# A change to a kernel

A Trainium2 kernel in Tile for eight cores. Each change is traced through the code before it is run; then its result is given, and at the end why.

## The reference

~~~python
import jax, jax.numpy as jnp
from jax import lax
import numpy as np
D_MODEL = 1024
BATCH = 1
SEQ = 1024
DEPTH = 1
GLA_HEADS = 4
GLA_V = D_MODEL // 2
GLA_DV = GLA_V // GLA_HEADS
GLA_DK = GLA_DV // 2
GLA_QK = GLA_HEADS * GLA_DK
GLA_GATE_RANK = 16
GLA_GATE_NORMALIZER = 16.0
HGRN_HEADS = 4
HGRN_V = D_MODEL - GLA_V
HGRN_DV = HGRN_V // HGRN_HEADS
HGRN_DK = 128
HGRN_K = HGRN_HEADS * HGRN_DK
MIX_WIDTH = GLA_V + HGRN_V
CHUNK = 64
D_FF = 4 * D_MODEL
N_MOD = 6
EPS = 1e-6
IN_SPLITS = (GLA_QK, GLA_QK, GLA_V, GLA_GATE_RANK, GLA_V,
             HGRN_K, HGRN_K, HGRN_V, HGRN_V)
IN_WIDTH = sum(IN_SPLITS)
IN_OFFSETS = [int(o) for o in np.cumsum(IN_SPLITS)[:-1]]
kernel_name = "hymba_style_gla_hgrn2_adaln_layer"
def rms_norm(x, gain=None):
    xf = x.astype(jnp.float32)
    y = xf * lax.rsqrt(jnp.mean(xf * xf, axis=-1, keepdims=True) + EPS)
    if gain is not None:
        y = y * gain.astype(jnp.float32)
    return y.astype(x.dtype)
def modulate(h, shift, scale):
    return h * (1.0 + scale[:, None, :]) + shift[:, None, :]
def split_heads(t, n_heads):
    b, s, w = t.shape
    return t.reshape(b, s, n_heads, w // n_heads).transpose(0, 2, 1, 3)
def merge_heads(t):
    b, h, s, d = t.shape
    return t.transpose(0, 2, 1, 3).reshape(b, s, h * d)
def chunk_gated_linear_attention(q, k, v, log_a, chunk):
    b, h, s, dk = q.shape
    dv = v.shape[-1]
    n = s // chunk
    q = q.reshape(b, h, n, chunk, dk)
    k = k.reshape(b, h, n, chunk, dk)
    v = v.reshape(b, h, n, chunk, dv)
    cum = jnp.cumsum(log_a.reshape(b, h, n, chunk, dk), axis=3)
    cum_mid = cum[:, :, :, chunk // 2 - 1:chunk // 2, :]
    cum_last = cum[:, :, :, chunk - 1:chunk, :]
    q_rel = q * jnp.exp(cum - cum_mid)
    k_rel = k * jnp.exp(cum_mid - cum)
    causal = jnp.tril(jnp.ones((chunk, chunk), dtype=bool))
    scores = jnp.where(causal, jnp.einsum('bhncd,bhnsd->bhncs', q_rel, k_rel), 0.0)
    o_intra = jnp.einsum('bhncs,bhnse->bhnce', scores, v)
    k_to_end = k * jnp.exp(cum_last - cum)
    chunk_update = jnp.einsum('bhncd,bhnce->bhnde', k_to_end, v)
    chunk_decay = jnp.exp(cum_last[:, :, :, 0, :])
    def step(state, inp):
        decay, update = inp
        return decay[..., None] * state + update, state
    state0 = jnp.zeros((b, h, dk, dv), dtype=q.dtype)
    _, states_prev = lax.scan(step, state0,
                              (jnp.moveaxis(chunk_decay, 2, 0), jnp.moveaxis(chunk_update, 2, 0)))
    states_prev = jnp.moveaxis(states_prev, 0, 2)
    o_inter = jnp.einsum('bhncd,bhnde->bhnce', q * jnp.exp(cum), states_prev)
    return (o_intra + o_inter).reshape(b, h, s, dv)
def hybrid_mixer(h, layer, w_in, gla_gate_w2, gla_gate_b2, gla_norm_g,
                 hgrn_lb_logits, hgrn_norm_g, w_out):
    f32 = jnp.float32
    proj = h @ w_in
    gq, gk, gv, g_lr, g_gate, hq, hf, hi, h_gate = jnp.split(proj, IN_OFFSETS, axis=-1)
    gate_logits = (g_lr @ gla_gate_w2 + gla_gate_b2).astype(f32)
    log_a_gla = jax.nn.log_sigmoid(gate_logits) / GLA_GATE_NORMALIZER
    o_gla = chunk_gated_linear_attention(
        split_heads(gq.astype(f32), GLA_HEADS) * (GLA_DK ** -0.5),
        split_heads(gk.astype(f32), GLA_HEADS),
        split_heads(gv.astype(f32), GLA_HEADS),
        split_heads(log_a_gla, GLA_HEADS), CHUNK)
    o_gla = merge_heads(rms_norm(o_gla, gla_norm_g)).astype(h.dtype) * jax.nn.silu(g_gate)
    lb = jnp.cumsum(jax.nn.softmax(hgrn_lb_logits.astype(f32), axis=0), axis=0)[layer]
    forget = lb + (1.0 - lb) * jax.nn.sigmoid(hf.astype(f32))
    o_hgrn = chunk_gated_linear_attention(
        split_heads(jax.nn.silu(hq.astype(f32)), HGRN_HEADS),
        split_heads(1.0 - forget, HGRN_HEADS),
        split_heads(hi.astype(f32), HGRN_HEADS),
        split_heads(jnp.log(forget), HGRN_HEADS), CHUNK)
    o_hgrn = merge_heads(rms_norm(o_hgrn, hgrn_norm_g)).astype(h.dtype) * jax.nn.silu(h_gate)
    return jnp.concatenate([o_gla, o_hgrn], axis=-1) @ w_out
def setup_float32(seed: int = 0) -> dict:
    key = jax.random.key(0)
    ks = jax.random.split(key, 14)
    nrm = jax.random.normal
    f32 = jnp.float32
    return {
        "x": nrm(ks[0], (BATCH, SEQ, D_MODEL), f32),
        "c": nrm(ks[1], (BATCH, D_MODEL), f32),
        "w_ada": nrm(ks[2], (DEPTH, D_MODEL, N_MOD * D_MODEL), f32) * (D_MODEL ** -0.5),
        "b_ada": nrm(ks[3], (DEPTH, N_MOD * D_MODEL), f32) * 0.02,
        "w_in": nrm(ks[4], (DEPTH, D_MODEL, IN_WIDTH), f32) * (D_MODEL ** -0.5),
        "gla_gate_w2": nrm(ks[5], (DEPTH, GLA_GATE_RANK, GLA_QK), f32) * (GLA_GATE_RANK ** -0.5),
        "gla_gate_b2": nrm(ks[6], (DEPTH, GLA_QK), f32) * 0.02,
        "gla_norm_g": 1.0 + 0.02 * nrm(ks[7], (DEPTH, GLA_DV), f32),
        "hgrn_lb_logits": nrm(ks[8], (DEPTH + 1, HGRN_K), f32) * 0.1,
        "hgrn_norm_g": 1.0 + 0.02 * nrm(ks[9], (DEPTH, HGRN_DV), f32),
        "w_out": nrm(ks[10], (DEPTH, MIX_WIDTH, D_MODEL), f32) * (MIX_WIDTH ** -0.5),
        "w_mlp1": nrm(ks[11], (DEPTH, D_MODEL, D_FF), f32) * (D_MODEL ** -0.5),
        "w_mlp2": nrm(ks[12], (DEPTH, D_FF, D_MODEL), f32) * (D_FF ** -0.5),
        "final_norm_g": 1.0 + 0.02 * nrm(ks[13], (D_MODEL,), f32),
    }
def reference_float32(x, c, w_ada, b_ada, w_in, gla_gate_w2, gla_gate_b2, gla_norm_g,
              hgrn_lb_logits, hgrn_norm_g, w_out, w_mlp1, w_mlp2, final_norm_g):
    cond = jax.nn.silu(c)
    for layer in range(DEPTH):
        mod = cond @ w_ada[layer] + b_ada[layer]
        shift1, scale1, gate1, shift2, scale2, gate2 = jnp.split(mod, N_MOD, axis=-1)
        h = modulate(rms_norm(x), shift1, scale1)
        y = hybrid_mixer(h, layer, w_in[layer], gla_gate_w2[layer], gla_gate_b2[layer],
                         gla_norm_g[layer], hgrn_lb_logits, hgrn_norm_g[layer], w_out[layer])
        x = x + gate1[:, None, :] * y
        h = modulate(rms_norm(x), shift2, scale2)
        y = jnp.square(jax.nn.relu(h @ w_mlp1[layer])) @ w_mlp2[layer]
        x = x + gate2[:, None, :] * y
    return rms_norm(x, final_norm_g)
_drawn_inputs = setup_float32
def setup_float32(seed=0):
    import zlib
    import numpy as np
    out = dict(_drawn_inputs(seed))
    spreads = {}
    factors = {'gla_gate_b2': 8.0,
     'gla_norm_g': 8.0,
     'hgrn_lb_logits': 8.0,
     'hgrn_norm_g': 8.0,
     'final_norm_g': 2.838}
    for name, (base, spread) in spreads.items():
        noise = np.random.default_rng([zlib.crc32(name.encode()), seed]).standard_normal(out[name].shape)
        drawn = base * np.exp(spread * noise) if base else spread * noise
        out[name] = __import__('jax').numpy.asarray(drawn.astype(out[name].dtype))
    for name, factor in factors.items():
        out[name] = (out[name] * factor).astype(out[name].dtype)
    return out
def setup_inputs():
    return {k: jnp.asarray(v).astype(jnp.bfloat16) for k, v in setup_float32(0).items()}
def reference(**inputs):
    out = reference_float32(**{k: v.astype(jnp.float32) for k, v in inputs.items()})
    return jax.tree.map(lambda v: v.astype(jnp.bfloat16), out)
~~~

## The kernel

This version passes the check below. Parts that the changes do not touch are left out, as marked.

~~~python
import ml_dtypes
import numpy as np
import concourse.bass as bass
import concourse.tile as tile
from concourse import mybir
from concourse.expressions import smax, smin
from concourse.libnrt import get_dma_mask_from_physical, logical_to_physical_core_id
from concourse.replica_groups import PhysicalAddress
from contextlib import ExitStack
F32 = mybir.dt.float32
BF16 = mybir.dt.bfloat16
ACT = mybir.ActivationFunctionType
ALU = mybir.AluOpType
AX = mybir.AxisListType
ENG = mybir.EngineType
ALL = ("core_a", "core_b", "hbm")
GROUPS = [list(range(8))]
EPS = 1e-6
def input_shard_spec():
    return {
        "c": (None, ALL),
        "w_ada": (None, ALL, None),
    }
def _core_table():
    tab = np.zeros((8, 128, 8), np.float32)
    for r in range(8):
        h = float(r >= 4)
        g = 1.0 - h
        tab[r, :, 0] = h
        tab[r, :, 1] = g
        tab[r, :, 3] = -h
        tab[r, :, 4] = np.log(1.0 if h else 0.25)
        tab[r, :, 6] = 1.0 if h else 1.0 / 16.0
        tab[r, :, 7] = -tab[r, :, 6]
    return tab
def kernel(tc, ins, outs):
# ... lines 37 to 44 left out
        mask_np[s, s % 64:] = 1.0
    cst_np = np.concatenate([np.eye(128, dtype=np.float32), mask_np], axis=1).astype(ml_dtypes.bfloat16)
    cst_d = nc.inline_tensor(cst_np, name="cst")
    pid = nc.partition_id(engines=[ENG.SP, ENG.Activation, ENG.Pool])
    mx = smax(pid - 4, 0)
    g = smin(smax(pid - 3, 0), 1)
    hd = pid - g * 4
    odd = pid % 2
    def at(v, hi):
        return nc.s_assert_within(v, 0, hi)
    with ExitStack() as st:
        per = st.enter_context(tc.tile_pool(name="per", bufs=1))
        psA = st.enter_context(tc.tile_pool(name="psA", bufs=1, space=bass.MemoryType.PSUM))
        early = per
        def bank(nm, tag, dt=F32):
            return psA.tile([128, 512 if dt == F32 else 1024], dt, name=nm, tag=tag)
        def ptile(sh, dt, nm, **kw):
            return per.tile(list(sh), dt, name=nm, **kw)
        mg0 = ptile([128, 8, 16], F32, "mg0")
        mg1 = ptile([128, 8, 32], F32, "mg1")
        mT = [ptile([128, 8, 64], BF16, f"mT{h}") for h in range(2)]
        h2x = [ptile([128, 2, 8, 64], BF16, f"h2x{h}") for h in range(2)]
        prx = [ptile([128, 8, 64], F32, f"prx{h}") for h in range(2)]
        xT = [[ptile([128, 8, 4, 64], BF16, f"xT{h}{b}") for b in range(2)] for h in range(2)]
        every = [ptile([128, 8, 512], BF16, f"every{h}") for h in range(2)]
        ones = ptile([128, 128], BF16, "ones")
        nc.vector.memset(ones[:], 1.0)
        nc.vector.memset(every[0][:], 0.0)
        nc.vector.memset(every[1][:, 0:2, :], 0.0)
        ms = ExitStack()
        ms.enter_context(tc.manual_schedule(engines={ENG.PE, ENG.Activation, ENG.DVE, ENG.SP, ENG.Pool}))
        tab = ptile([128, 8], F32, "tab")
        nc.gpsimd.dma_start(out=tab[:], in_=core_tab[bass.ds(pid, 1), :, :].rearrange("o p f -> (o p) f"))
        w2t = ptile([128, 128], BF16, "w2t")
        lrT = ptile([128, 8, 128], BF16, "lrT")
        b2t = ptile([1, 128], BF16, "b2t")
        nc.gpsimd.memset(w2t[:], 0.0)
        nc.gpsimd.memset(b2t[:], 0.0)
        nc.gpsimd.memset(lrT[:], 0.0)
        nc.gpsimd.dma_start(out=w2t[0:16, 0:64], in_=w2g[0, :, bass.ds(at(hd * 64, 192), 64)])
        nc.gpsimd.dma_start(out=b2t[:, 0:64], in_=b2g[:, bass.ds(at(hd * 64, 192), 64)])
        bada_t = ptile([48, 128], BF16, "bada_t")
        nc.gpsimd.dma_start(out=bada_t[:], in_=b_ada[0, :].rearrange("(j p) -> j p", p=128))
        cx = ExitStack()
        cc = cx.enter_context(tc.collective(
            replica_groups=GROUPS, shared_outs=[mg0[:], mg1[:], mT[0][:], mT[1][:], *(t[:] for p in xT for t in p),
                                               *(t[:, 1] for t in h2x), *(t[:] for t in prx), *(e[:] for e in every)], sems=14))
        big = []
        def after(i, j, why):
            tc.add_manual_dep(
                i.ins, j.ins.name,
                mybir.DependencyInfo(mybir.DependencyClass.Sync, mybir.DependencyReason.DATA), reason=why)
        def load(dst, src, depth=3):
            i = nc.sync.dma_start(out=dst, in_=src)
            big.append(i)
            if len(big) > depth:
                after(i, big[-1 - depth], "limit the loads in flight")
            return i
        def wcols(off, n):
            return w_in[0, :, bass.ds(at(off, 3600 - n), n)].rearrange("(k p) f -> p k f", p=128)
        xo = ptile([128, 1024], BF16, "xo")
        nc.sync.dma_start(out=xo[0:64, :], in_=x[0, bass.ds(at(pid * 64, 448), 64), :])
        nc.scalar.dma_start(out=xo[64:128, :], in_=x[0, bass.ds(at(pid * 64 + 512, 960), 64), :])
        c_t = ptile([128, 1], BF16, "c_t")
        nc.sync.dma_start(out=c_t[:], in_=c[0, :].rearrange("(p o) -> p o", o=1))
        wa0 = ptile([128, 2048], BF16, "wa0", tag="wa0")
        cst = ptile([128, 192], BF16, "cst")
        nc.sync.dma_start(out=cst[:], in_=cst_d[:, :])
        ident, mask = cst[:, 0:128], cst[:, 128:192]
        wlr = ptile([128, 8, 16], BF16, "wlr")
        nc.sync.dma_start(out=wlr[:], in_=w_in[0, :, 1024:1040].rearrange("(k p) f -> p k f", p=128))
        nc.sync.dma_start(out=wa0[:], in_=w_ada[0, :, 0:2048])
        wz = ptile([128, 8, 128], BF16, "wz")
        wq = ptile([128, 8, 128], BF16, "wq")
        wv = ptile([128, 8, 128], BF16, "wv")
        wg = ptile([128, 8, 128], BF16, "wg")
        nc.sync.dma_start(out=wz[:], in_=wcols(pid * 128 + 1552, 128))
        lbl = ptile([128, 2], BF16, "lbl")
        ng = ptile([128, 2], BF16, "ng")
        for i in range(2):
            nc.sync.dma_start(
                out=lbl[:, i:i + 1],
                in_=ins["hgrn_lb_logits"][i, bass.ds(at(hd * 128, 384), 128)].rearrange("(p o) -> p o", o=1))
        nc.sync.dma_start(out=ng[:, 0:1], in_=ins["gla_norm_g"][0, :].rearrange("(p o) -> p o", o=1))
        nc.sync.dma_start(out=ng[:, 1:2], in_=ins["hgrn_norm_g"][0, :].rearrange("(p o) -> p o", o=1))
        flagH, flagG = tab[:, 0:1], tab[:, 1:2]
        ones1 = ptile([1, 512], BF16, "ones1")
        nc.vector.memset(ones1[:], 1.0)
        epsc = ptile([128, 1], F32, "epsc")
        nc.vector.memset(epsc[:], EPS)
        scz = []
        for h in range(2):
# ... lines 137 to 146 left out
        nc.vector.tensor_tensor(xr[:], xs[:, 0:1], xs[:, 1:2], ALU.add)
        nc.scalar.activation(ct[:], c_t[:], ACT.Exp, scale=-1.0)
        nc.vector.tensor_scalar(ct[:], ct[:], 1.0, None, op0=ALU.add)
        nc.vector.reciprocal(ct[:], ct[:])
        cs = ptile([128, 1], BF16, "cs")
        nc.vector.tensor_tensor(cs[:], c_t[:], ct[:], ALU.mult)
        nc.scalar.activation(xr[:], xr[:], ACT.Ln, scale=1.0 / 1024, bias=epsc[:])
        nc.scalar.activation(xr[:], xr[:], ACT.Exp, scale=-0.5)
        xn = ptile([128, 1024], BF16, "xn")
        nc.vector.tensor_scalar(xn[:], xo[:], xr[:], None, op0=ALU.mult)
        def dummies(n):
            wm = bank(f"wm{len(warmed)}", "p2")
            warmed.append(n)
            for i in range(n):
                nc.tensor.matmul(wm[:, 0:128], ones[:], ones[:], start=True, stop=True)
        warmed = []
        dummies(40)
        pslr = bank("pslr", "p3", BF16)
        plv = pslr[:].rearrange("p (k c) -> p k c", k=8)
        for k in range(8):
            nc.tensor.transpose(plv[0:16, k, :], wlr[:, k, :], ident)
        nc.scalar.copy(lrT[0:16], plv[0:16])
        dummies(4)
        pst = bank("pst", "p0", BF16)
        ptv = pst[:].rearrange("p (k c) -> p k c", k=8)
        for k in range(8):
            nc.tensor.transpose(ptv[:, k, :], xn[:, k * 128:(k + 1) * 128], ident)
        xnT = [ptile([128, 8, 64], BF16, f"xnT{h}") for h in range(2)]
        nc.vector.tensor_copy(xnT[0][:], ptv[:, :, 0:64])
        psm = bank("psm", "p4")
        for j in range(16):
            nc.tensor.matmul(psm[:, j:j + 1], wa0[:, j * 128:(j + 1) * 128], cs[:], start=True, stop=True)
        mp0 = ptile([128, 16], F32, "mp0")
        mp_i = nc.vector.tensor_copy(mp0[:], psm[:, 0:16])
        nc.vector.tensor_scalar(w2t[:], w2t[:], flagG, None, op0=ALU.mult)
        inc = cc.remote_dma_broadcast_einops(mg0[:], mp0[:], remote_sem=cc.sems[0], repeat="R p f -> S p R f")
        cc.wait_inc(cc.sems[0], inc, acquire=[mg0[:]])
        def x_send(h):
            for b in range(2):
                inc = cc.remote_dma_broadcast_einops(
                    xT[h][b][:].rearrange("p r k c -> p r (k c)"), xnT[h][:, b * 4:b * 4 + 4, :].rearrange("p k c -> p (k c)"),
                    remote_sem=cc.sems[4 + 2 * h + b], repeat="R p f -> S p R f")
                cc.wait_inc(cc.sems[4 + 2 * h + b], inc, acquire=[xT[h][b][:]])
        x_send(0)
        psb = bank("psb", "p5", BF16)
        nc.tensor.transpose(psb[:, 0:48], bada_t[:], ident[0:48, 0:48])
        bad = ptile([128, 48], F32, "bad")
        nc.vector.tensor_copy(bad[:], psb[:, 0:48])
# ... lines 195 to 198 left out
        for hh in range(2):
            psz = bank(f"psz{hh}", f"p{6 + hh}")
            dummies(2 * hh)
            pzv = psz[:].rearrange("p (k c) -> p k c", k=4)
            for k in range(4):
                nc.tensor.matmul(pzv[:, k, :], lrT[:, hh * 4 + k, :], w2t[:], start=(k == 0), stop=False)
            nc.tensor.matmul(psz[:], identH[:], wz[:, hh * 4:hh * 4 + 4, :].rearrange("p k c -> p (k c)"), start=False, stop=True)
            nc.scalar.copy(wze[:, hh * 4:hh * 4 + 4, :], pzv)
# ... lines 207 to 217 left out
        def wqcols(off):
            return wcols(pid * 64 + mx * 64 + off, 64)
# ... lines 220 to 224 left out
        grow = ptile([128, 512], BF16, "grow")
# ... lines 226 to 238 left out
        def x_mod(h, b, on_pool=()):
            for i in range(4):
                k = b * 4 + i
                d = xm[h][b][:, i, :].rearrange("p (r c) -> p r c", r=8)
                if i == 3:
                    nc.scalar.activation(d, xT[h][b][:, :, i, :], ACT.Identity, scale=mod0[:, 8 + k:9 + k], bias=mod0[:, k:k + 1])
                else:
                    eng = nc.gpsimd if i in on_pool else nc.vector
                    eng.tensor_scalar(d, xT[h][b][:, :, i, :], mod0[:, 8 + k:9 + k], mod0[:, k:k + 1], op0=ALU.mult, op1=ALU.add)
        k4 = ptile([128, 8], F32, "k4")
        lb, ck, ab, nck, gain = (k4[:, i:i + 1] for i in range(5))
        def consts():
            lf32 = ptile([128, 2], F32, "lf32")
            nc.vector.tensor_copy(lf32[:], lbl[:])
            lm = ptile([128, 1], F32, "lm")
            nc.vector.tensor_tensor(lm[:], lf32[:, 0:1], lf32[:, 1:2], ALU.max)
            nc.vector.tensor_scalar(lf32[:], lf32[:], lm[:], None, op0=ALU.subtract)
            nc.scalar.activation(lf32[:], lf32[:], ACT.Exp)
            gf = ptile([128, 2], F32, "gf")
            nc.vector.tensor_copy(gf[:], ng[:])
            nc.vector.tensor_tensor(gf[:, 0:1], gf[:, 0:1], flagG, ALU.mult)
            nc.vector.scalar_tensor_tensor(gain, gf[:, 1:2], flagH, gf[:, 0:1], ALU.mult, ALU.add)
            ls = ptile([128, 1], F32, "ls")
            nc.vector.tensor_tensor(ls[:], lf32[:, 0:1], lf32[:, 1:2], ALU.add)
            nc.vector.reciprocal(ls[:], ls[:])
            nc.vector.scalar_tensor_tensor(lb, lf32[:, 0:1], ls[:], flagH, ALU.mult, ALU.mult)
            nc.vector.scalar_tensor_tensor(ck, lf32[:, 1:2], ls[:], flagH, ALU.mult, ALU.mult)
            nc.vector.tensor_tensor(ab, lb, flagG, ALU.add)
            nc.vector.tensor_scalar(nck, ck, -1.0, None, op0=ALU.mult)
        zp, qp, gp, vp = [None] * 2, [None] * 2, [None] * 2, [None] * 2
        def proj(w, h, nm, tag, bias=None, at=None):
            ps = bank(f"ps_{nm}{h}", tag)
            for k in range(8):
                nc.tensor.matmul(ps[:], w[:, k, :], xm[h][k // 4][:, k % 4, :], start=(k == 0), stop=(k == 7 and bias is None))
                if at is not None and k in at:
                    at[k]()
            if bias is not None:
                nc.tensor.matmul(ps[:], bias[:], ones1[:], start=False, stop=True)
            return ps
        def proj_v(h, rows, tag):
            if rows[0] == 0:
                vp[h] = bank(f"vp{h}", tag)
            for r in rows:
                for k in range(8):
                    nc.tensor.matmul(vp[h][:, r * 128:(r + 1) * 128], xm[h][k // 4][:, k % 4, r * 128:(r + 1) * 128], wv[:, k, :], start=(k == 0), stop=(k == 7))
        def sb(nm, h, dt=BF16, sh=(128, 512)):
            return ptile(sh, dt, f"{nm}{h}")
        SG, W, WG, LF, CUM, EP, EM, RHO, QR, KR, KT, V, U = ([None, None] for _ in range(13))
        mids = ptile([128, 17], F32, "mids")
        def z_a(h):
            SG[h] = sb("sg", h, F32)
            W[h] = sb("w", h, F32)
            nc.scalar.activation(SG[h][:], zp[h][:], ACT.Abs)
            nc.scalar.activation(SG[h][:], SG[h][:], ACT.Exp, scale=-1.0)
            nc.scalar.activation(SG[h][:], SG[h][:], ACT.Ln, bias=1.0)
        def z_w(h):
            nc.vector.scalar_tensor_tensor(W[h][:], zp[h][:], 0.0, SG[h][:], ALU.min, ALU.subtract)
        def z_b(h):
            LF[h] = sb("lf", h, F32)
            nc.scalar.activation(SG[h][:], W[h][:], ACT.Exp)
            nc.scalar.activation(LF[h][:], SG[h][:], ACT.Ln, scale=ck, bias=ab)
        def z_wg(h):
            WG[h] = sb("wgt", h, F32)
            nc.vector.tensor_scalar(WG[h][:], W[h][:], flagG, None, op0=ALU.mult)
        def z_scan(h):
            CUM[h] = sb("cum", h, F32)
            init = 0.0 if h == 0 else CUM[0][:, 511:512]
            nc.vector.tensor_tensor_scan(CUM[h][:], LF[h][:], WG[h][:], init, ALU.add, ALU.add)
            cv = CUM[h][:].rearrange("p (n c) -> p n c", c=64)
            mid = cv[:, :, 31:32]
            nc.vector.tensor_tensor(LF[h][:].rearrange("p (n c) -> p n c", c=64), cv, mid.to_broadcast([128, 8, 64]), ALU.subtract)
            nc.gpsimd.tensor_copy(mids[:, 1 + h * 8:9 + h * 8].unsqueeze(2), mid)
            RHO[h] = sb("rho", h, F32, (128, 8))
            lo = 1 - h
            nc.gpsimd.tensor_tensor(RHO[h][:, lo:8], mids[:, 1 + h * 8 + lo:9 + h * 8], mids[:, h * 8 + lo:8 + h * 8], ALU.subtract)
        def z_em(h):
            EM[h] = sb("em", h)
            nc.scalar.activation(EM[h][:], LF[h][:], ACT.Exp, scale=tab[:, 7:8])
            lo = 1 - h
            nc.scalar.activation(RHO[h][:, lo:8], RHO[h][:, lo:8], ACT.Exp, scale=tab[:, 6:7])
        def z_ep(h):
            EP[h] = sb("ep", h)
            nc.scalar.activation(EP[h][:], LF[h][:], ACT.Exp, scale=tab[:, 6:7], bias=tab[:, 4:5])
        def k_ts(h):
            KR[h] = sb("kr", h)
            nc.gpsimd.tensor_scalar(KR[h][:], SG[h][:], nck, ck, op0=ALU.mult, op1=ALU.add)
        def k_a(h):
            nc.vector.scalar_tensor_tensor(KR[h][0:64, :], qp[h][64:128, :], tab[0:64, 1:2], KR[h][0:64, :], ALU.mult, ALU.add)
        def sigm(dst, src, scale):
            t = ptile([128, 512], F32, f"sgm_{dst.tensor.name}", tag="sgm", bufs=2)
            nc.scalar.activation(t[:], src, ACT.Exp, scale=scale)
            def rest():
                nc.scalar.activation(t[:], t[:], ACT.Ln, bias=1.0)
                nc.scalar.activation(dst, t[:], ACT.Exp, scale=-1.0)
            return rest
        def q_act(h):
            QR[h] = sb("qr", h)
            return sigm(QR[h][:], qp[h][:], tab[:, 3:4])
        def q_pre(h):
            nc.vector.tensor_tensor(QR[h][:], QR[h][:], qp[h][:], ALU.mult)
        def k_fin(h):
            nc.vector.tensor_tensor(KR[h][:], KR[h][:], EM[h][:], ALU.mult)
        def q_fin(h):
            nc.vector.tensor_tensor(QR[h][:], QR[h][:], EP[h][:], ALU.mult)
        def v_evac(h, eng):
            V[h] = sb("v", h, BF16, (128, 4, 128))
            eng(V[h][:], vp[h][:].rearrange("p (r c) -> p r c", c=128))
        def g_act(h):
            U[h] = sb("u", h)
            sigm(U[h][:], gp[h][:], -1.0)()
        def g_mul(h):
            nc.vector.tensor_tensor(U[h][:], U[h][:], gp[h][:], ALU.mult)
        ktv = [None, None]
        def kt_pe(h):
            ktp = bank(f"ktp{h}", ("p2", "p6")[h], BF16)
            ktv[h] = ktp[:, 0:512].rearrange("p (r c) -> p r c", c=128)
            for r in range(4):
                nc.tensor.transpose(ktv[h][:, r, :], KR[h][:, r * 128:(r + 1) * 128], ident)
        def kt_ev(h, eng):
            KT[h] = sb("kt", h, BF16, (128, 4, 128))
            eng(KT[h][:], ktv[h])
        scv = [None, None]
        def sc_pe(h):
            scp = bank(f"scp{h}", f"p{6 + h}")
            scv[h] = scp[:, 0:256].rearrange("p (r c) -> p r c", c=64)
            for n in range(8):
                lo = (n % 2) * 64
                nc.tensor.matmul(scv[h][lo:lo + 64, n // 2, :], KR[h][:, n * 64:n * 64 + 64], QR[h][:, n * 64:n * 64 + 64], start=True, stop=True)
        def sc_ev(h):
            for lo in (0, 64):
                nc.vector.tensor_tensor(scz[h][lo:lo + 64, :, lo:lo + 64], scv[h][lo:lo + 64], mask[lo:lo + 64].unsqueeze(1).to_broadcast([64, 4, 64]), ALU.mult)
        up = [None, None]
        def u_pe(h):
            up[h] = []
            for par in range(2):
                lo = par * 64
                ub = bank(f"up{h}{par}", (("p4", "p0"), ("p5", "p0"))[h][par])
                uv = ub[:].rearrange("p (r c) -> p r c", c=128)
                for i in range(4):
                    nc.tensor.matmul(uv[:, i, :], KT[h][lo:lo + 64, i, :], V[h][lo:lo + 64, i, :], start=True, stop=True)
                up[h].append(uv)
        op = [None, None]
        Q = [None]
        TT = [[None] * 8, [None] * 8]
        def chain(h, fill):
            for n in range(8):
                u = up[h][n % 2][:, n // 2, :]
                Qn = ptile([128, 128], F32, f"Q{h}{n}", tag="Q", bufs=6)
                if h == 0 and n == 0:
                    nc.vector.tensor_copy(Qn[:], u)
                else:
                    T = ptile([128, 128], BF16, f"T{h}{n}", tag="T", bufs=8)
                    last = h == 1 and n == 7
                    if not last:
                        nc.vector.scalar_tensor_tensor(Qn[:], Q[0], RHO[h][:, n:n + 1], u, ALU.mult, ALU.add)
                    if n % 2 == 0 or n == 7:
                        nc.vector.tensor_scalar(T[:], Q[0], RHO[h][:, n:n + 1], None, op0=ALU.mult)
                    else:
                        nc.gpsimd.tensor_scalar(T[:], Q[0], RHO[h][:, n:n + 1], None, op0=ALU.mult)
                    TT[h][n] = T
                Q[0] = Qn[:]
                if n in fill:
                    fill[n]()
        def intra(h):
            op[h] = bank(f"op{h}", ("p2", "p4")[h])
            for i in range(4):
                nc.tensor.matmul(op[h][:, i * 128:i * 128 + 128], V[h][:, i, :], scz[h][:, i, :], start=(i == 0), stop=False)
        def inter(h):
            for n in range(8):
                if TT[h][n] is not None:
                    nc.tensor.matmul(op[h][:, n * 64:n * 64 + 64], TT[h][n][:], QR[h][:, n * 64:n * 64 + 64], start=False, stop=(n == 7))
        SQ = [None, None]
        def norm_a(h):
            SQ[h] = sb("sq", h)
            nc.scalar.activation(SQ[h][:], op[h][:], ACT.Square)
        def norm_u(h):
            nc.vector.scalar_tensor_tensor(U[h][:], op[h][:], gain, U[h][:], ALU.mult, ALU.mult)
        ssp = [None, None]
        mix = [None, None]
        def norm_pe(h):
            ssp[h] = bank(f"ssp{h}", "p0")
            nc.tensor.matmul(ssp[h][:], ones[:], SQ[h][:], start=True, stop=True)
        def norm_ln(h):
            nc.scalar.activation(W[h][:], ssp[h][:], ACT.Ln, scale=1.0 / 128, bias=epsc[:])
            nc.scalar.activation(SQ[h][:], W[h][:], ACT.Exp, scale=-0.5)
        def norm_b(h):
            mix[h] = nc.vector.tensor_tensor(U[h][:], U[h][:], SQ[h][:], ALU.mult)
            inc = cc.remote_dma_broadcast_einops(
                mT[h][:], U[h][:].rearrange("p (s f) -> p s f", s=8), remote_sem=cc.sems[2 + h], rearrange="R p S f -> S p R f")
            cc.wait_inc(cc.sems[2 + h], inc, acquire=[mT[h][:]])
        mod1 = ptile([128, 32], F32, "mod1")
        def mod_part():
            psm1 = bank("psm1", "p1")
            for j in range(32):
                nc.tensor.matmul(psm1[:, j:j + 1], wa1[j // 16][:, (j % 16) * 128:(j % 16 + 1) * 128], cs[:], start=True, stop=True)
            return psm1
        def mod_send(psm1):
            mp1 = ptile([128, 32], F32, "mp1")
            nc.scalar.copy(mp1[:], psm1[:, 0:32])
            inc = cc.remote_dma_broadcast_einops(mg1[:], mp1[:], remote_sem=cc.sems[1], repeat="R p f -> S p R f")
            cc.wait_inc(cc.sems[1], inc, acquire=[mg1[:]])
        def mod_a():
            nc.vector.tensor_reduce(mod1[:], mg1[:].rearrange("p r j -> p j r"), axis=AX.X, op=ALU.add)
        def mod_b():
            nc.vector.tensor_tensor(mod1[:], mod1[:], bad[:, 16:48], ALU.add)
            nc.vector.tensor_scalar(mod1[:, 16:24], mod1[:, 16:24], 1.0, None, op0=ALU.add)
        x1T = ptile([128, 8, 128], F32, "x1T")
        s2, ssq, ypv = [None, None], [None, None], [[None, None], [None, None]]
        def out_pe(h, b):
            yp = bank(f"yp{h}{b}", (("p2", "p0"), ("p3", "p4"))[h][b])
            yv = yp[:, 0:256].rearrange("p (m c) -> p m c", m=4)
            for m in range(4):
                for k in range(8):
                    lo = (b * 4 + m) * 128
                    nc.tensor.matmul(yv[:, m, :], wo[k // 4][:, k % 4, lo:lo + 128], mT[h][:, k, :], start=(k == 0), stop=(k == 7))
            ypv[h][b] = yv
        def out_x(h, b):
            rs = slice(h * 64, h * 64 + 64)
            if b == 0:
                s2[h] = ptile([128, 8, 64], BF16, f"s2{h}")
            for i in range(4):
                m = b * 4 + i
                nc.vector.scalar_tensor_tensor(x1T[:, m, rs], ypv[h][b][:, i, :], mod1[:, m:m + 1], xoT[:, m, rs], ALU.mult, ALU.add)
            nc.scalar.activation(s2[h][:, b * 4:b * 4 + 4, :], x1T[:, b * 4:b * 4 + 4, rs], ACT.Square)
        def out_ss(h):
            ssq[h] = bank(f"ssq{h}", ("p6", "p0")[h])
            for m in range(8):
                nc.tensor.matmul(ssq[h][:, 0:64], ones[:], s2[h][:, m, :], start=(m == 0), stop=(m == 7))
        r2 = [None, None]
        def out_ln(h):
            r2[h] = ptile([128, 64], F32, f"r2{h}")
            nc.scalar.activation(r2[h][:], ssq[h][:, 0:64], ACT.Ln, scale=1.0 / 1024, bias=epsc[:])
            nc.scalar.activation(r2[h][:], r2[h][:], ACT.Exp, scale=-0.5)
        def out_norm(h):
            rs = slice(h * 64, h * 64 + 64)
            hn = ptile([128, 8, 64], F32, f"hn{h}", tag=("wv", "wg")[h])
            nc.vector.tensor_tensor(hn[:], x1T[:, :, rs], r2[h][:].unsqueeze(1).to_broadcast([128, 8, 64]), ALU.mult)
            for m in range(8):
                d, sc, sh = h2x[h][:, 0, m, :], mod1[:, 16 + m:17 + m], mod1[:, 8 + m:9 + m]
                if m % 3 == 1:
                    nc.scalar.activation(d, hn[:, m, :], ACT.Identity, scale=sc, bias=sh)
                else:
                    (nc.gpsimd if m % 3 == 2 else nc.vector).tensor_scalar(d, hn[:, m, :], sc, sh, op0=ALU.mult, op1=ALU.add)
        def pair_send(dst, src, sem):
            for arm in tc.SwitchCoreId([ENG.Pool]):
                peer = logical_to_physical_core_id(arm.logical ^ 1, arm.node_id_4)
                m = get_dma_mask_from_physical(arm.pa.phys, peer)
                assert m == 0xFFFF
                pa = PhysicalAddress.from_phys(peer, node_id=arm.node_id_4)
                cc.remote_dma(dst, src, remote_sem=cc.sems[sem], pid=pa.pnc, routing_id=pa.rid, dma_engine_mask=m)
        def pair_wait(dst, sem):
            cc.wait_inc(cc.sems[sem], 16, acquire=[dst])
        uh = []
        nb = [0]
        def mlp1(h, js, sides, mid=None, sq=True):
            pu = bank(f"pu{nb[0]}", ("p2", "p1", "p6", "p2", "p2", "p1", "p6", "p3")[nb[0]])
            n = 64 * len(sides)
            pv = pu[:].rearrange("p (j c) -> p j c", c=n)
            lo = sides[0] * 64
            for jj, j in enumerate(js):
                for k in range(8):
                    nc.tensor.matmul(pv[:, jj, :], w1[j // 2][:, k, (j % 2) * 128:(j % 2 + 1) * 128],
                                     h2x[h][:, sides[0]:sides[-1] + 1, k, :], start=(k == 0), stop=(k == 7))
                if mid is not None and jj == 3:
                    mid()
            ur = ptile([128, 512], BF16, f"ur{nb[0]}", tag=f"kt{nb[0] % 2}")
            nb[0] += 1
            uv = ur[:].rearrange("p (j c) -> p j c", c=n)
            def square():
                nc.scalar.activation(ur[:], pu[:], ACT.Relu)
                nc.vector.tensor_tensor(uh[h][:, js[0]:js[-1] + 1, lo:lo + n], uv, uv, ALU.mult)
            if sq:
                square()
            return square
        def mlp2(dst, h, j, m, lo, n, start, stop):
            nc.tensor.matmul(dst, w2[m // 4 * 4 + j // 4][:, j % 4, (m % 4) * 128:(m % 4 + 1) * 128], uh[h][:, j, lo:lo + n], start=start, stop=stop)
        pw = []
        xp = []
        def gated(h, b, src, eng):
            for i in range(4):
                m = b * 4 + i
                if eng is nc.scalar:
                    nc.scalar.activation(pw[h][:, m, :], src[:, i, :], ACT.Copy, scale=mod1[:, 24 + m:25 + m])
                else:
                    nc.vector.tensor_scalar(pw[h][:, m, :], src[:, i, :], mod1[:, 24 + m:25 + m], None, op0=ALU.mult)
        x2T = []
        sq2 = []
        ssf = []
        pf = []
        def fin_x(h):
            nc.vector.tensor_tensor(xp[h][:], x1T[:, :, h * 64:h * 64 + 64], prx[h][:], ALU.add)
        def fin_ev(h, m, src):
            nc.vector.scalar_tensor_tensor(x2T[h][:, m, :], src, mod1[:, 24 + m:25 + m], xp[h][:, m, :], ALU.mult, ALU.add)
        def fin_sq(h, lo, n):
            nc.scalar.activation(sq2[h][:, lo:lo + n, :], x2T[h][:, lo:lo + n, :], ACT.Square)
        def fin_pe(h, m):
            for o in (0, 64):
                nc.tensor.matmul(ssf[h][o:o + 64, 0:1], sq2[h][:, m, :], ones[:, 0:1], start=(m == 0), stop=(m == 7))
            o = (m // 4) * 64
            nc.tensor.transpose(pf[h][o:o + 64, (m % 4) * 128:(m % 4 + 1) * 128], x2T[h][:, m, :], ident)
        fin = [None, None]
        def fin_out(h):
            rf = ptile([128, 1], F32, f"rf{h}")
            nc.scalar.activation(rf[:], ssf[h][:, 0:1], ACT.Ln, scale=1.0 / 1024, bias=epsc[:])
            nc.scalar.activation(rf[:], rf[:], ACT.Exp, scale=-0.5)
            fin[h] = ptile([128, 512], BF16, f"fin{h}", tag=f"kr{h}")
            nc.vector.scalar_tensor_tensor(fin[h][:], pf[h][:, 0:512], rf[:], grow[:], ALU.mult, ALU.mult)
        def gather(h):
            for arm in tc.SwitchCoreId([ENG.Pool]):
                rank = arm.logical % 8
                node = arm.node_id_4
                base = arm.logical - rank
                root = logical_to_physical_core_id(base, node)
                if rank == 0:
                    nc.gpsimd.tensor_copy(every[h][:, 0, :], fin[h][:])
                    inbound = 0
                    for src in range(1, 8):
                        m = get_dma_mask_from_physical(logical_to_physical_core_id(base + src, node), root)
                        inbound += bin(m).count("1")
                    cc.wait_inc(cc.sems[12 + h], inbound, acquire=[every[h][:]])
                else:
                    pa = PhysicalAddress.from_phys(root, node_id=node)
                    cc.remote_dma(
                        every[h][:, rank, :], fin[h][:], remote_sem=cc.sems[12 + h], pid=pa.pnc, routing_id=pa.rid,
                        dma_engine_mask=get_dma_mask_from_physical(arm.pa.phys, root))
            for b in range(2):
                nc.sync.dma_start(
                    out=out[0, h * 512:(h + 1) * 512, b * 512:(b + 1) * 512].rearrange("(r j) f -> j r f", j=64),
                    in_=every[h][b * 64:(b + 1) * 64, :, :])
        dve, act = nc.vector.tensor_copy, nc.scalar.copy
        x_mod(0, 0)
        x_mod(0, 1)
        ev_i = nc.scalar.copy(xnT[1][:], ptv[:, :, 64:128])
        after(i_wg, ev_i, "behind the gather")
        x_send(1)
        nc.gpsimd.memset(every[1][:, 2:5, :], 0.0)
        zp[0] = proj(wze, 0, "z", "p4", b2t)
        qp[0] = proj(wq, 0, "q", "p6")
        consts()
        z_a(0)
        z_w(0)
        z_wg(0)
        z_b(0)
        x_mod(1, 0)
        k_ts(0)
        x_mod(1, 1, on_pool=(0, 1))
        proj_v(0, (0, 1, 2, 3), "p0")
        nc.scalar.copy(xoT[:], pov)
        z_scan(0)
        v_evac(0, act)
        q_rest = q_act(0)
        z_em(0)
        k_a(0)
        k_fin(0)
        q_rest()
        z_ep(0)
        def g0_kt():
            gp[0] = proj(wg, 0, "g", "p3")
            kt_pe(0)
            kt_ev(0, dve)
        zp[1] = proj(wze, 1, "z", "p5", b2t, at={3: g0_kt, 5: lambda: u_pe(0)})
        q_pre(0)
        g_act(0)
        z_a(1)
        def qs():
            q_fin(0)
            sc_pe(0)
        psm1 = mod_part()
        def sm():
            sc_ev(0)
            mod_send(psm1)
        chain(0, {1: qs, 4: sm})
        nc.gpsimd.memset(every[1][:, 5:8, :], 0.0)
        qp[1] = proj(wq, 1, "q", "p7")
        intra(0)
        inter(0)
        norm_a(0)
        g_mul(0)
        norm_u(0)
        norm_pe(0)
        norm_ln(0)
        z_w(1)
        mod_a()
        norm_b(0)
        z_wg(1)
        mod_b()
        w1 = []
        for i in range(8):
            t = ptile([128, 8, 256], BF16, f"w1_{i}")
            i_ld = load(t[:], w_m1[0, :, bass.ds(at(odd * 2048 + i * 256, 3840), 256)].rearrange("(k p) f -> p k f", p=128))
            if i == 3:
                after(i_ld, mix[0], "let the exchange pass")
            w1.append(t)
        w2 = []
        for i in range(8):
            t = ptile([128, 4, 512], BF16, f"w2_{i}", tag=("xT00", "xT01", "xT10", "xT11", "wa1_0", "wa1_1", "xm10", "xm11")[i])
            load(t[:], w_m2[0, bass.ds(at(odd * 2048 + (i % 4) * 512, 3584), 512), (i // 4) * 512:(i // 4 + 1) * 512].rearrange(
# ... lines 636 to 638 left out
        k_ts(1)
        proj_v(1, (0, 1, 2, 3), "p1")
        z_scan(1)
        q_act(1)()
        def out0():
            out_pe(0, 0)
            out_pe(0, 1)
        v_evac(1, act)
        z_em(1)
        gp[1] = proj(wg, 1, "g", "p3", at={3: out0})
        out_x(0, 0)
        out_x(0, 1)
# ... lines 651 to 661 left out
        def us1():
            u_pe(1)
            sc_pe(1)
        uh[:] = [ptile([128, 16, 128], BF16, f"uh{h}", tag=f"xm0{h}") for h in range(2)]
        square = mlp1(0, range(0, 8), (0,), sq=False, mid=us1)
        g_act(1)
        chain(1, {1: lambda: sc_ev(1)})
        square()
        pair_wait(h2x[0][:, 1], 8)
        intra(1)
        def inter1():
            inter(1)
            norm_a(1)
            g_mul(1)
            norm_u(1)
        def ss1():
            norm_pe(1)
            norm_ln(1)
            norm_b(1)
        mlp1(0, range(8, 16), (0,), mid=inter1)
        ss1()
        mlp1(0, range(0, 8), (1,))
        mlp1(0, range(8, 16), (1,))
        def ya_pe(b, mid=None):
            y = bank(f"ya{b}", ("p5", "p7")[b])
            yv = y[:].rearrange("p (m c) -> p m c", c=128)
            for i0 in (0, 2):
                for j0 in (0, 8):
                    for i in (i0, i0 + 1):
                        for j in range(j0, j0 + 8):
                            mlp2(yv[:, i, :], 0, j, b * 4 + i, 0, 128, i == 0 and j == 0, i == 3 and j == 15)
                if i0 == 0 and mid is not None:
                    mid()
            gated(0, b, yv[:, :, 64:128], nc.scalar)
            ya.append(yv)
# ... lines 697 to 699 left out
        def out1():
            for b in range(2):
                out_pe(1, b)
                out_x(1, b)
        def ss2():
            out_ss(1)
            out_ln(1)
            out_norm(1)
            pair_send(h2x[1][:, 1], h2x[1][:, 0], 9)
        ya_pe(0, mid=out1)
        ss2()
        ya_pe(1)
        pair_send(prx[0][:], pw[0][:], 10)
        pair_wait(h2x[1][:, 1], 9)
        mlp1(1, range(0, 8), (0,))
        mlp1(1, range(0, 8), (1,))
        pair_wait(prx[0][:], 10)
        x2T[:] = [ptile([128, 8, 64], BF16, f"x2T{h}", tag=("wa0", "wz")[h]) for h in range(2)]
        sq2[:] = [ptile([128, 8, 64], BF16, f"sq2{h}", tag=f"s2{h}") for h in range(2)]
        fin_x(0)
        mlp1(1, range(8, 16), (1,))
        for m in range(8):
            fin_ev(0, m, ya[m // 4][:, m % 4, 0:64])
        for q in range(2):
            fin_sq(0, q * 4, 4)
        mlp1(1, range(8, 16), (0,))
        for b in range(2):
            y = bank(f"yc{b}", ("p4", "p0")[b])
            yv = y[:, 0:256].rearrange("p (m c) -> p m c", c=64)
            for i in range(4):
                for j in range(16):
                    mlp2(yv[:, i, :], 1, j, b * 4 + i, 64, 64, j == 0, j == 15)
            if b == 0:
                ssf[:] = [bank(f"ssf{h}", "p6") for h in range(2)]
                pf[:] = [bank(f"pf{h}", "p3", BF16) for h in range(2)]
                for m in range(8):
                    fin_pe(0, m)
                fin_out(0)
            gated(1, b, yv, (nc.scalar, nc.vector)[b])
        pair_send(prx[1][:], pw[1][:], 11)
        pair_wait(prx[1][:], 11)
        gather(0)
        for b in range(4):
            yb = bank(f"yb{b}", ("p2", "p1", "p5", "p7")[b])
            for i in range(2):
                for j in range(16):
                    mlp2(yb[:, i * 64:(i + 1) * 64], 1, j, 2 * b + i, 0, 64, j == 0, j == 15)
            if b == 0:
                fin_x(1)
            for i in range(2):
                fin_ev(1, 2 * b + i, yb[:, i * 64:(i + 1) * 64])
            fin_sq(1, 2 * b, 2)
        for m in range(8):
            fin_pe(1, m)
        fin_out(1)
        gather(1)
        cx.close()
        ms.close()
~~~

## The check

Each version is built for the chip and then run in the instruction-level simulator with its race detector on. The run must end, and the outputs must be finite and agree with the reference within bounds. A version can fail by a data race, a semaphore race, a deadlock, NaN or inf, wrong values, a read of memory that it has not written, or a refusal by the build. The simulator fills memory that was never written with NaN and refuses most reads of bytes that still belong to an earlier tile. Tile gives a tile its slot at its first write; tiles of one tag take their slots in the order in which the code first writes them, while other ready work may be reordered; a deadlock over slots is found when the kernel is built.

## Change 1, to the kernel above

~~~diff
--- before.py
+++ after.py
@@ -66,7 +66,7 @@
         h2x = [ptile([128, 2, 8, 64], BF16, f"h2x{h}") for h in range(2)]
         prx = [ptile([128, 8, 64], F32, f"prx{h}") for h in range(2)]
         xT = [[ptile([128, 8, 4, 64], BF16, f"xT{h}{b}") for b in range(2)] for h in range(2)]
-        every = [ptile([128, 8, 512], BF16, f"every{h}") for h in range(2)]
+        every = [ptile([128, 8, 512 + 2 * h], BF16, f"every{h}") for h in range(2)]
         ones = ptile([128, 128], BF16, "ones")
         nc.vector.memset(ones[:], 1.0)
         nc.vector.memset(every[0][:], 0.0)
@@ -491,7 +491,7 @@
         uh = []
         nb = [0]
         def mlp1(h, js, sides, mid=None, sq=True):
-            pu = bank(f"pu{nb[0]}", ("p2", "p1", "p6", "p2", "p2", "p1", "p6", "p3")[nb[0]])
+            pu = bank(f"pu{nb[0]}", ("p2", "p1", "p6", "p2", "p2", "p1", "p6", "p2")[nb[0]])
             n = 64 * len(sides)
             pv = pu[:].rearrange("p (j c) -> p j c", c=n)
             lo = sides[0] * 64
@@ -531,40 +531,42 @@
             nc.vector.scalar_tensor_tensor(x2T[h][:, m, :], src, mod1[:, 24 + m:25 + m], xp[h][:, m, :], ALU.mult, ALU.add)
         def fin_sq(h, lo, n):
             nc.scalar.activation(sq2[h][:, lo:lo + n, :], x2T[h][:, lo:lo + n, :], ACT.Square)
-        def fin_pe(h, m):
+        def fin_pe(h, m, first, last):
             for o in (0, 64):
-                nc.tensor.matmul(ssf[h][o:o + 64, 0:1], sq2[h][:, m, :], ones[:, 0:1], start=(m == 0), stop=(m == 7))
+                nc.tensor.matmul(ssf[h][o:o + 64, 0:1], sq2[h][:, m, :], ones[:, 0:1], start=first, stop=last)
             o = (m // 4) * 64
             nc.tensor.transpose(pf[h][o:o + 64, (m % 4) * 128:(m % 4 + 1) * 128], x2T[h][:, m, :], ident)
-        fin = [None, None]
-        def fin_out(h):
-            rf = ptile([128, 1], F32, f"rf{h}")
-            nc.scalar.activation(rf[:], ssf[h][:, 0:1], ACT.Ln, scale=1.0 / 1024, bias=epsc[:])
-            nc.scalar.activation(rf[:], rf[:], ACT.Exp, scale=-0.5)
-            fin[h] = ptile([128, 512], BF16, f"fin{h}", tag=f"kr{h}")
-            nc.vector.scalar_tensor_tensor(fin[h][:], pf[h][:, 0:512], rf[:], grow[:], ALU.mult, ALU.mult)
-        def gather(h):
+        fin = [ptile([128, 512 + 2 * h], BF16, f"fin{h}") for h in range(2)]
+        rf = [ptile([128, 1], F32, "rf0")[:], fin[1][:, 512:514].bitcast(F32)]
+        def fin_r(h):
+            rl = ptile([128, 1], F32, f"rl{h}")
+            nc.scalar.activation(rl[:], ssf[h][:, 0:1], ACT.Ln, scale=1.0 / 1024, bias=epsc[:])
+            nc.scalar.activation(rf[h], rl[:], ACT.Exp, scale=-0.5)
+        def gather(moves, sem, last=1):
             for arm in tc.SwitchCoreId([ENG.Pool]):
                 rank = arm.logical % 8
                 node = arm.node_id_4
                 base = arm.logical - rank
                 root = logical_to_physical_core_id(base, node)
                 if rank == 0:
-                    nc.gpsimd.tensor_copy(every[h][:, 0, :], fin[h][:])
+                    for dst, src in moves:
+                        nc.gpsimd.tensor_copy(dst(0), src)
                     inbound = 0
                     for src in range(1, 8):
                         m = get_dma_mask_from_physical(logical_to_physical_core_id(base + src, node), root)
                         inbound += bin(m).count("1")
-                    cc.wait_inc(cc.sems[12 + h], inbound, acquire=[every[h][:]])
+                    if last:
+                        cc.wait_inc(cc.sems[12 + sem], inbound * last, acquire=[every[sem][:]])
                 else:
                     pa = PhysicalAddress.from_phys(root, node_id=node)
-                    cc.remote_dma(
-                        every[h][:, rank, :], fin[h][:], remote_sem=cc.sems[12 + h], pid=pa.pnc, routing_id=pa.rid,
-                        dma_engine_mask=get_dma_mask_from_physical(arm.pa.phys, root))
-            for b in range(2):
-                nc.sync.dma_start(
-                    out=out[0, h * 512:(h + 1) * 512, b * 512:(b + 1) * 512].rearrange("(r j) f -> j r f", j=64),
-                    in_=every[h][b * 64:(b + 1) * 64, :, :])
+                    for dst, src in moves:
+                        cc.remote_dma(
+                            dst(rank), src, remote_sem=cc.sems[12 + sem], pid=pa.pnc, routing_id=pa.rid,
+                            dma_engine_mask=get_dma_mask_from_physical(arm.pa.phys, root))
+        def fin_cols(c0, w):
+            nc.vector.tensor_tensor(fin[1][:, c0:c0 + w], pf[1][:, c0:c0 + w], grow[:, c0:c0 + w], ALU.mult)
+        def fin_send(c0, w, last):
+            gather([(lambda r: every[1][:, r, c0:c0 + w], fin[1][:, c0:c0 + w])], 1, last)
         dve, act = nc.vector.tensor_copy, nc.scalar.copy
         x_mod(0, 0)
         x_mod(0, 1)
@@ -722,7 +724,8 @@
             fin_ev(0, m, ya[m // 4][:, m % 4, 0:64])
         for q in range(2):
             fin_sq(0, q * 4, 4)
-        mlp1(1, range(8, 16), (0,))
+        ssf[:] = [bank(f"ssf{h}", "p6") for h in range(2)]
+        pf[:] = [bank(f"pf{h}", "p3", BF16) for h in range(2)]
         for b in range(2):
             y = bank(f"yc{b}", ("p4", "p0")[b])
             yv = y[:, 0:256].rearrange("p (m c) -> p m c", c=64)
@@ -730,28 +733,52 @@
                 for j in range(16):
                     mlp2(yv[:, i, :], 1, j, b * 4 + i, 64, 64, j == 0, j == 15)
             if b == 0:
-                ssf[:] = [bank(f"ssf{h}", "p6") for h in range(2)]
-                pf[:] = [bank(f"pf{h}", "p3", BF16) for h in range(2)]
                 for m in range(8):
-                    fin_pe(0, m)
-                fin_out(0)
+                    fin_pe(0, m, m == 0, m == 7)
+                fin_r(0)
+                nc.vector.scalar_tensor_tensor(fin[0][:], pf[0][:, 0:512], rf[0], grow[:], ALU.mult, ALU.mult)
+                gather([(lambda r: every[0][:, r, :], fin[0][:])], 0)
+                for q in range(2):
+                    nc.sync.dma_start(
+                        out=out[0, 0:512, q * 512:(q + 1) * 512].rearrange("(r j) f -> j r f", j=64),
+                        in_=every[0][q * 64:(q + 1) * 64, :, :])
             gated(1, b, yv, (nc.scalar, nc.vector)[b])
         pair_send(prx[1][:], pw[1][:], 11)
         pair_wait(prx[1][:], 11)
-        gather(0)
+        mlp1(1, range(8, 16), (0,))
         for b in range(4):
-            yb = bank(f"yb{b}", ("p2", "p1", "p5", "p7")[b])
-            for i in range(2):
+            yb = bank(f"yb{b}", ("p5", "p7", "p1", "p4")[b])
+            ms2 = (b, b + 4)
+            for i, m in enumerate(ms2):
                 for j in range(16):
-                    mlp2(yb[:, i * 64:(i + 1) * 64], 1, j, 2 * b + i, 0, 64, j == 0, j == 15)
+                    mlp2(yb[:, i * 64:(i + 1) * 64], 1, j, m, 0, 64, j == 0, j == 15)
             if b == 0:
                 fin_x(1)
-            for i in range(2):
-                fin_ev(1, 2 * b + i, yb[:, i * 64:(i + 1) * 64])
-            fin_sq(1, 2 * b, 2)
-        for m in range(8):
-            fin_pe(1, m)
-        fin_out(1)
-        gather(1)
+            if b == 2:
+                for m in (0, 4, 1, 5):
+                    fin_pe(1, m, m == 0, False)
+                fin_cols(0, 256)
+                fin_send(0, 256, 0)
+            if b == 3:
+                for m in (2, 6):
+                    fin_pe(1, m, False, False)
+                fin_cols(256, 128)
+                fin_send(256, 128, 0)
+            for i, m in enumerate(ms2):
+                fin_ev(1, m, yb[:, i * 64:(i + 1) * 64])
+                fin_sq(1, m, 1)
+        for m in (3, 7):
+            fin_pe(1, m, False, m == 7)
+        fin_r(1)
+        fin_cols(384, 128)
+        fin_send(384, 130, 3)
+        for q in range(4):
+            for p in (2 * q, 2 * q + 1):
+                rows, rms = every[1][:, p, 0:512], every[1][:, p, 512:514].bitcast(F32)
+                nc.vector.tensor_scalar(rows, rows, rms, None, op0=ALU.mult)
+            for b, eng in ((0, nc.sync), (1, nc.scalar)):
+                eng.dma_start(
+                    out=out[0, 512 + q * 128:640 + q * 128, b * 512:(b + 1) * 512].rearrange("(r j) f -> j r f", j=64),
+                    in_=every[1][b * 64:(b + 1) * 64, 2 * q:2 * q + 2, 0:512])
         cx.close()
         ms.close()
~~~

### Trace

1. Hunks in order.
 - `every[1]` becomes [128, 8, 514] BF16, one row 1028 bytes.
 - The eighth `pu` bank moves from p3 to p2.
 - `fin_pe` takes its start and stop flags as arguments.
 - `fin` leaves tags kr0/kr1 for two own tiles. `rf[1]` is `fin[1][:, 512:514].bitcast(F32)`, and `rl{h}` is new.
 - `gather` takes a list of moves, a semaphore index and a `last` multiplier. `fin_cols` and `fin_send` are new.
 - The last `mlp1` moves behind the pair exchange on sem 11. `gather(0)` moves forward, ahead of `pair_send(prx[1]...)`.
 - The `yb` banks become p5, p7, p1, p4, with m pairs (b, b+4).
 - The final scaling is done on `every[1]` by VectorE, and the stores are split over SP and ACT.

2. PSUM tags. For p2, `pu4` (nb 4) is read by its Relu long before `pu7` writes. For p3, `yp10` is consumed by `out_x(1, 0)`, then `pf0`, then `pf1`; with `pu7` gone nothing else stands in between. `pf0`'s last read is the `scalar_tensor_tensor` into `fin[0]` under yc's b == 0, and `pf1`'s first write is under yb's b == 2. For p6, `pu6` is read by its Relu, then `ssf0` by `fin_r(0)`, then `ssf1`. Every release precedes the next first write in code order on all engines, so no slot cycle forms.

3. `yb` banks. p5 and p7 held `ya0` and `ya1`; their last readers are `gated(0, ...)` and the eight `fin_ev(0, m, ya...)`, both before yc. p1 held `pu5`, already relu'd. p4 held `yc0`, read by `gated(1, 0, yv, nc.scalar)`. All four are free before yb0 to yb3.

4. Does the moved `mlp1(1, range(8, 16), (0,))` leave a reader early? `yc` reads `uh[1][:, j, 64:128]`, written by nb 5 (j 0..7) and nb 6 (j 8..15). `yb` reads columns 0:64, written by nb 4 and nb 7, and nb 7 now stands right before the yb loop. No operand is read ahead of its writer.

5. The yb loop by hand.
 - b = 0: m = 0, 4; `fin_x(1)`, `fin_ev`, `fin_sq(1, m, 1)`.
 - b = 1: m = 1, 5.
 - b = 2: matmuls for m = 2, 6, then `fin_pe` on 0, 4, 1, 5, whose `x2T` and `sq2` exist; `fin_cols(0, 256)`; then `fin_ev` for 2, 6.
 - b = 3: `fin_pe` on 2, 6, `fin_cols(256, 128)`, then `fin_ev` for 3, 7.
 - After the loop: 3, 7 and columns 384:512.
 - m = 0 and 4 fill pf columns 0:128 on partitions 0:64 and 64:128; 1 and 5 fill 128:256; 2 and 6 fill 256:384; 3 and 7 fill 384:512. Each `fin_cols` reads exactly finished columns.

6. Accumulation in `ssf1`. Start is set only at m = 0, once for partitions 0:64 and once for 64:128, which are different quadrants. Stop is at m = 7. The yb groups in between lie in other banks, and the transposes go to p3. By the Trainium skill's PSUM page a start clears only its own bank and written quadrants, so the eight adds survive the interleaving.

7. Can PE transposes for m = 2, 6 into `pf1` meet VectorE still reading columns 0:256 of that bank? Both accesses name the same tile, and Tile serialises two engines on one bank within a tensor. The pair is ordered. The transposes write 128 aligned BF16 columns, an even count, so every pair fills its own word.

8. Bitcasts. `fin[1]` columns 512:514 start at byte 1024. In `every[1]` row p they start at 1028p + 1024, a multiple of 4, and element 514p + 512 is even, so the F32 view is aligned. `rf[1]` is written by ACT from `rl`. Columns 512:514 travel with `fin_send(384, 130, 3)`, which follows `fin_r(1)`.

9. Are columns 512:514 written on cores that receive nothing? The memsets `every[1][:, 0:2, :]`, `[:, 2:5, :]` and `[:, 5:8, :]` take the full last dimension, now 514. Non-root cores scale zeros by 0.0, which stays finite. On the root, rows 1..7 come from peers and row 0 from three `tensor_copy` pieces 0:256, 256:384, 384:514, leaving no gap.

10. Semaphore 13. Each peer sends three DMAs with the same mask, so the total is 3 × inbound, and the only wait is `inbound * last` with last = 3. The first two calls skip the wait under `if last:`. No smaller threshold exists that a mixed set of increments could satisfy, and full arrival of all three is what the wait means. For sem 12, one send per peer and last = 1: consistent.

11. Does the early `gather(0)` deadlock? The root's Pool waits on sem 12 before sending `prx[1]`. Peers send `fin[0]` before their own sem 11 exchange, and `fin[0]` needs only `prx[0]` (sem 10), earlier exchanges and local work. Rank 1 later waits for the root's sem 11 send, after it has already sent `fin[0]`. No circle.

12. Ordering of root memory. Early remote pieces write `every[1]` rows 1..7, while the root writes only row 0 until the acquire. The root's last memset precedes `k_ts(1)` in Pool code; VectorE waits for the `KR[1]` that `k_ts(1)` writes, and the broadcast of `norm_b(1)` waits for VectorE's later `U[1]`; that broadcast feeds the peers' `mT[1]`, on which their `fin[1]` depends. VectorE's scaling touches `every[1]` after the acquiring wait, and each store reads its two scaled rows.

13. Row 0's last piece: Pool copies 130 BF16 elements, two of them halves of an F32. Would a value conversion spoil them? The high half is an ordinary BF16 number. The low half is arbitrary bits: about 1 in 256 has exponent all ones and looks like NaN or Inf. Normal patterns survive a BF16 copy. A canonicalised or flushed one alters the factor by under 2^-7, small against BF16 bounds. A simulator that objects to NaN-looking input would object here, or at the remote DMA of the same bytes; the Trainium skill does not say, so a risk remains.

14. Values. x2 × g is rounded to BF16 and then scaled by the per-token factor, present on both partition halves because `ssf` is formed on both. The store maps (r j) with r = 2 rows per q, token 512 + 128q + 64r + j, matching ranks 2q and 2q+1.

15. Space. The `fin` tiles add about 2 KiB, `every[1]` 32 bytes, and `rl` is small. The left-out lines allocate tiles, so no total can be formed. The printed tiles look near 200 KiB of about 208 KiB, a modest risk.

16. Forecast: no certain fault stands. The riskiest new access is the F32 factor carried as two BF16 columns, closed by the full-width memsets and by `fin_send(384, 130, 3)` after `fin_r(1)`. Remaining doubts are NaN-looking low halves and SBUF space. The version should pass.

Verdict before the run: it passes the check (chance of passing: 71 in 100).

### Result

The version produced NaN or inf.

~~~text
concourse.bass_interp.WorkerFailure: Worker process crashed during simulation: 6 (exit code 1), 7 (exit code 1)
Worker 6 raised bass_rust.NonfiniteError: fin1_478 has 2 nan elements, 0.01201923076923077%
(The other workers' errors are in this exception's `raised`, and on stderr.)
~~~

## Trying a fix

Step 13 named it. Two elements at 0.01201923 % make 16640, or 128 × 130: `fin_send(384, 130, 3)` read as BF16. Workers 6 and 7 are senders; the message is worker 6's. One token's NaN-looking low half, on both partition halves, makes two. Every piece needs an F32 view.

~~~diff
--- before.py
+++ after.py
@@ -567,5 +567,5 @@
             nc.vector.tensor_tensor(fin[1][:, c0:c0 + w], pf[1][:, c0:c0 + w], grow[:, c0:c0 + w], ALU.mult)
         def fin_send(c0, w, last):
-            gather([(lambda r: every[1][:, r, c0:c0 + w], fin[1][:, c0:c0 + w])], 1, last)
+            gather([(lambda r: every[1][:, r, c0:c0 + w].bitcast(F32), fin[1][:, c0:c0 + w].bitcast(F32))], 1, last)
         dve, act = nc.vector.tensor_copy, nc.scalar.copy
         x_mod(0, 0)
~~~

The factor now moves as one finite F32, and each BF16 pair as an F32 whose high half is an ordinary BF16 number. All offsets and widths, 514r included, are even. Bytes, semaphore counts and space stay the same. Risks are a bitcast of a strided slice in a remote DMA, and a later race that the early stop hid. Both weigh little. Chance of passing: 84 in 100.

The patched version passed the check.

The run confirms the cure in the simulator; the patched version was not run on a chip. The remote DMAs move the same bytes under another type, so for them the patch only quiets the check. The root's Pool copy becomes an F32 one. Nothing of the change is given up.

"Every piece needs an F32 view" is false: of the three pieces, only 384:514 holds the factor. That "One token's NaN-looking low half" makes two is likely but not shown. The printed lines show no other place to mend.

## Why change 1 failed

The deciding rule is that the source of a remote DMA is tested under the type of its view, and a nonfinite element in it stops the run. The message gives it, and the passing run bears it out. Before the change the factor stayed in its own F32 tile `rf{h}` and was read only by `fin_out` on its own core, so no view ever cut it in two.

On a chip the remote DMA has equal dtypes and no cast, so the bytes would arrive intact: there only the checker objects.

The trace in hindsight. Step 13 found the place and even the rate, "about 1 in 256 has exponent all ones", but closed with "a risk remains". It never multiplied. Each core has 64 distinct factors and eight cores have 512, so about two NaN low halves are expected, and a run with none has a chance of roughly one in seven. The check's own text lists NaN or inf as a failure, so a failure by NaN or inf was the likelier forecast. Step 16 then called the access "closed" by the memsets and by the order after `fin_r(1)`; those show only that the bytes are written, not that they are finite as BF16.

Step 11 is wrong that the root's Pool waits on sem 12 before sending `prx[1]`: `cc.wait_inc` holds no engine here and gates later accesses to `every[0]`. Its conclusion of no deadlock stands. Step 15's "near 200 KiB" has no printed sum behind it. The space doubt did not materialise: the failing version and the patched version both built and ran.

To carry over. When a change packs an F32 value into columns of a BF16 tile, list each instruction or DMA that reads those columns under the narrow float type, and multiply the chance of an all-ones exponent in the low half by the number of distinct values over all cores.
